# A change to a kernel

A Trainium2 kernel in Tile. Each change is traced through the code before it is run; then its result is given, and at the end why.

## The inputs

From the reference program:

~~~python
D_MODEL = 1024
BATCH = 1
SEQ = 256
DEPTH = 2
N_A_LAYERS = DEPTH // 2
N_B_LAYERS = DEPTH - N_A_LAYERS
HEAD_DIM = 64
A_HEADS = D_MODEL // (2 * HEAD_DIM)
A_VDIM = 2 * HEAD_DIM
A_QK_WIDTH = A_HEADS * 2 * HEAD_DIM
A_V_WIDTH = A_HEADS * A_VDIM
B_HEADS = D_MODEL // HEAD_DIM
B_WIDTH = B_HEADS * HEAD_DIM
FFN_HIDDEN = 256 * ((8 * D_MODEL // 3 + 255) // 256)
BLOCK_Q = 128
NUM_BUCKETS = 32
MAX_DISTANCE = 128
N_MOD = 9
EPS = 1e-6
DEPTH_2 = 1
N_MEM = 256
SC_WIDTH = D_MODEL
SC_KERNEL = 3
CF_WIDTH = D_MODEL
CF_KERNEL = 31
XA_HEADS = 4
XA_HEAD_DIM = D_MODEL // XA_HEADS
PEER_HEADS = 8
PEER_NKEYS = 128
PEER_TOPK = 16
PEER_QDIM = 256
PEER_HALF = PEER_QDIM // 2
PEER_EXPERTS = PEER_NKEYS * PEER_NKEYS
PEER_CHUNK = 128
IN_COLS = 3 * SC_WIDTH + 2 * CF_WIDTH + 2 * D_MODEL
_drawn_inputs = setup_inputs
def setup_inputs(seed=0):
    out = dict(first_inputs(seed))
    for name, value in second_inputs(seed + 1).items():
        if name != "x":
            out[name + "_2"] = value
    return out
def setup_inputs(seed=0):
    import zlib
    import numpy as np
    out = dict(_drawn_inputs(seed))
    spreads = {}
    factors = {'norm_g': 3.036,
     'a_lambda': 4.542,
     'a_subln_g': 3.97,
     'kv_ada_b': 3.365,
     'kv_norm_g': 4.913,
     'cf_b_pw1_2': 4.069,
     'cf_conv_b_2': 2.688,
     'cf_ln_g_2': 3.91,
     'cf_ln_b_2': 4.441,
     'cf_b_pw2_2': 3.095,
     'norm_xa_g_2': 8.0,
     'norm_mem_g_2': 7.204,
     'final_norm_g_2': 8.036,
     'norm_peer_g_2': 8.0,
     'peer_u_2': 2.673}
    for name, (base, spread) in spreads.items():
        noise = np.random.default_rng([zlib.crc32(name.encode()), seed]).standard_normal(out[name].shape)
        drawn = base * np.exp(spread * noise) if base else spread * noise
        out[name] = __import__('jax').numpy.asarray(drawn.astype(out[name].dtype))
    for name, factor in factors.items():
        out[name] = (out[name] * factor).astype(out[name].dtype)
    return out
~~~

## The kernel

This version passes the check below. Parts that the changes do not touch are left out, as marked.

~~~python
import math
from contextlib import ExitStack, nullcontext
import numpy as np
import concourse.bass as bass
import concourse.tile as tile
from concourse import mybir
from concourse._compat import with_exitstack
F32 = mybir.dt.float32
F32R = mybir.dt.float32r
BF16 = mybir.dt.bfloat16
U32 = mybir.dt.uint32
AF = mybir.ActivationFunctionType
ALU = mybir.AluOpType
PSUM = bass.MemoryType.PSUM
D = 1024
T = 256
KT = 8
FH = 2816
FKT = FH // 128
TE = T + 2
EPS = 1e-6
BIG = 1e30
NEG = -3.0e38
NB = 32
LAM0 = 0.8 - 0.6 * math.exp(-0.3 * 0)
VEC = {}
_n = 0
for _name, _cnt in (
    ("norm_g", 48), ("ada_b", 144), ("kv_ada_b", 16), ("kv_norm_g", 8), ("final_g", 8),
    ("norm_mix_g_2", 8), ("cf_b_pw1_2", 16), ("sc_conv_w_2", 24), ("cf_conv_w_2", 248),
    ("cf_conv_b_2", 8), ("cf_ln_g_2", 8), ("cf_ln_b_2", 8), ("cf_b_pw2_2", 8),
    ("norm_xa_g_2", 8), ("norm_mem_g_2", 8), ("norm_peer_g_2", 8), ("a_subln_g", 1),
):
    VEC[_name] = (_n, _cnt)
    _n += _cnt
NVEC = _n
def t5_bucket(rel):
    n = np.maximum(rel, 0)
    me = NB // 2
    nf = np.maximum(n, 1).astype(np.float32)
    large = me + (np.log(nf / me) / math.log(128 / me) * (NB - me)).astype(np.int32)
    return np.where(n < me, n, np.minimum(large, NB - 1))
@with_exitstack
def forward(ctx: ExitStack, tc: tile.TileContext, io, out, tap=None):
    nc = tc.nc
    pe, act, dve, pool, sync = nc.tensor, nc.scalar, nc.vector, nc.gpsimd, nc.sync
    const = ctx.enter_context(tc.tile_pool(name="const", bufs=1))
    xp = ctx.enter_context(tc.tile_pool(name="xp", bufs=1))
    hp = ctx.enter_context(tc.tile_pool(name="hp", bufs=1))
    ps = ctx.enter_context(tc.tile_pool(name="ps", bufs=4, space=PSUM))
    wkp = [None]
    BANKS = {"mm": 3, "lg": 2, "pt": 1, "po": 2}
    def bank(tag, shape):
        return ps.tile(shape, F32, tag=tag, name=tag, bufs=BANKS[tag])
    def mm_bank(shape):
        return bank("mm", shape)
    def work(tag, shape, dt=F32, bufs=2, pool_=None):
        return (pool_ or wkp[0]).tile(shape, dt, tag=tag, name=tag, bufs=bufs)
    cst = const.tile([128, 4, 128], F32, name="cst")
    vec = const.tile([128, NVEC], F32, name="vec")
    xT = xp.tile([128, KT, T], F32, name="xT")
    ones0 = const.tile([128, 256], F32, name="ones0")
    ones = ones0[:, 0:128]
    eps_c = const.tile([128, 1], F32, name="eps_c")
    dve.memset(ones0, 0.0)
    dve.memset(ones, 1.0)
    dve.memset(eps_c, EPS)
    ident, flip, tri, iota = (cst[:, i, :] for i in range(4))
    def v(name, i=0, n=1):
        c = VEC[name][0] + i
        return vec[:, c:c + n]
    class Weights:
        def __init__(self, pool_, raw_bufs, bufs):
            self.p, self.rb, self.b = pool_, raw_bufs, bufs
            self.raw = None
        def pieces(self, src, n=2048, whole=(), loads=1):
            raw = self.p.tile([128, 2048], F32, tag="raw", name="raw", bufs=self.rb)
            for i in range(loads):
                c = slice(i * n // loads, (i + 1) * n // loads)
                last_load[0] = sync.dma_start(out=raw[:, c], in_=src[:, c])
            o = 0
            while o < n:
                m = min(1024, n - o)
                yield (raw[:, o:o + m],) if o // 1024 in whole else self.split(raw[:, o:o + m], m)
                o += m
        def split(self, r, m):
            hi = self.p.tile([128, 1024], F32R, tag="whi", name="whi", bufs=self.b)
            lo = self.p.tile([128, 1024], F32R, tag="wlo", name="wlo", bufs=self.b)
            act.activation(hi[:, :m], r, AF.Copy)
            last_split[0] = dve.tensor_tensor(lo[:, :m], r, hi[:, :m], op=ALU.subtract)
            return hi, lo
    background = []
    last_load = [None]
    last_split = [None]
    paced = [False]
    rate = [1.0, 0.0]
    def after(ref):
        return tc.issue_after(ref[0].ins) if ref[0] is not None else nullcontext()
    def step(n=1):
        for _ in range(n):
            while background:
                try:
                    with after(last_split) if paced[0] else nullcontext():
                        next(background[0])
                    break
                except StopIteration:
                    background.pop(0)
    def tick():
        rate[1] += rate[0]
        while rate[1] >= 1.0:
            rate[1] -= 1.0
            step()
    def mm3(o, a, b, start, stop):
        pe.matmul(o, a[0], b[0], start=start, stop=False)
        pe.matmul(o, a[0], b[1], start=False, stop=False)
        pe.matmul(o, a[1], b[0], start=False, stop=stop)
    def tok(h, k, a=0, b=T):
        return h[0][:, k, a:b], h[1][:, k, a:b]
    def blk(piece, k, n=128):
        return piece[0][:, k * n:(k + 1) * n], piece[1][:, k * n:(k + 1) * n]
    def split_into(pair_hi, pair_lo, src, func=AF.Copy, **kw):
        act.activation(pair_hi, src, func, **kw)
        dve.tensor_tensor(pair_lo, src, pair_hi, op=ALU.subtract)
    class Stat:
        def __init__(self, on_pe=False):
            self.ps = bank("po", [128, 2, 128])
            self.acc = None
            self.k = 0
            self.on_pe = on_pe
        def sum(self, sq, first, last_):
            for t in range(2):
                o, b = (self.ps, ones0) if first and t == 0 else (self.ps[:, t, :], ones)
                pe.matmul(o, sq[:, t * 128:(t + 1) * 128], b, start=first and t == 0,
                          stop=last_ and t == 1, skip_group_check=True)
        def add(self, ap, scale=1.0):
            sq = work("sq", [128, T], bufs=3)
            act.activation(sq, ap, AF.Square, scale=scale)
            self.k += 1
            if self.on_pe:
                self.sum(sq, self.k == 1, self.k == KT)
            elif self.k == KT:
                self.sum(self.acc, True, False)
                self.sum(sq, False, True)
            elif self.acc is None:
                self.acc = sq
            else:
                acc = work("sqa", [128, T], bufs=3)
                pool.tensor_tensor(acc, self.acc, sq, op=ALU.add)
                self.acc = acc
        def rstd(self):
            r = work("rstd", [128, 2], bufs=3)
            act.activation(r, self.ps[:, :, 0], AF.Sqrt, scale=1.0 / D, bias=eps_c)
            dve.reciprocal(r, r)
            return r
        def rstd_after(self, r1):
            r = work("rstd", [128, 2], bufs=3)
            dve.tensor_tensor(r, r1, r1, op=ALU.mult)
            dve.tensor_tensor(r, self.ps[:, :, 0], r, op=ALU.mult)
            act.activation(r, r, AF.Sqrt, scale=1.0 / D, bias=eps_c)
            dve.reciprocal(r, r)
            return r
    def along_row(r):
        o = bank("pt", [128, T])
        for t in range(2):
            pe.matmul(o[:, t * 128:(t + 1) * 128], r[:, t:t + 1].to_broadcast([128, 128]), ident,
                      start=True, stop=True)
        return o
    def h_tiles():
        return (hp.tile([128, KT, TE], F32R, tag="hhi", name="hi"), hp.tile([128, KT, TE], F32R, tag="hlo", name="lo"))
    class Norm:
        def __init__(self, a, b=None, h=None):
            self.a, self.b = a, b
            self.h = h_tiles() if h is None else h
            if b is not None and h is None:
                hi, lo = (t[:, :, T:TE] for t in self.h)
                bb = b.unsqueeze(2).to_broadcast([128, KT, 2])
                act.activation(hi, bb, AF.Copy)
                dve.tensor_tensor(lo, bb, hi, op=ALU.subtract)
        def add(self, k):
            hi, lo = tok(self.h, k)
            act.activation(hi, xT[:, k, :], AF.Copy, scale=self.a[:, k:k + 1])
            dve.scalar_tensor_tensor(lo, xT[:, k, :], self.a[:, k:k + 1], hi, op0=ALU.mult, op1=ALU.subtract)
        def scaled_by(self, st, r=None, scale=1.0):
            self.row = along_row(st.rstd() if r is None else r)
            self.row_s = const.tile([128, T], F32, tag="row", name="row", bufs=1)
            act.activation(self.row_s, self.row, AF.Copy, scale=scale)
            return self
        def pair(self, p0, p1, keep=None):
            n = T if self.b is None else TE
            o = [bank(t, [128, n]) for t in ("mm", "lg")]
            for k in range(KT):
                for oo, pp in zip(o, (p0, p1)):
                    mm3(oo, blk(pp, k), tok(self.h, k, 0, n), k == 0, k == KT - 1)
            self.scale(keep)
            res = []
# ... lines 196 to 204 left out
        def scale(self, keep=None, r=None):
            row = self.row if r is None else along_row(r)
            for k in range(KT):
                hi, lo = tok(self.h, k)
                t = work("nt", [128, T], bufs=3) if keep is None else keep[:, k, :]
                dve.scalar_tensor_tensor(t, xT[:, k, :], self.a[:, k:k + 1], row, op0=ALU.mult, op1=ALU.mult)
                if self.b is None:
                    split_into(hi, lo, t)
                else:
                    act.activation(hi, t, AF.Identity, bias=self.b[:, k:k + 1])
                    dve.scalar_tensor_tensor(lo, t, self.b[:, k:k + 1], hi, op0=ALU.add, op1=ALU.subtract)
    def fm_pair(p0, p1, h):
        o = [mm_bank([128, T]), mm_bank([128, T])]
        for k in range(KT):
            for oo, pp in zip(o, (p0, p1)):
                mm3(oo, blk(pp, k), tok(h, k), k == 0, k == KT - 1)
        return o
    def fm_one(p, h, h32=None, n=T):
        o = mm_bank([128, n])
        for k in range(KT):
            if len(p) == 1:
                pe.matmul(o, p[0][:, k * 128:(k + 1) * 128], h32[:, k, :], start=(k == 0), stop=(k == KT - 1))
                continue
            mm3(o, blk(p, k), tok(h, k, 0, n), k == 0, k == KT - 1)
        return o
    def proj_fm(W, name, h, consume, c0=0, c1=None, whole=(), h32=None, ahead=None, norm=None, wide=False):
        src = io[name]
        for c in range(c0, src.shape[0] if c1 is None else c1):
            late = (norm is not None) + (norm is not None or wide) if c == c0 else norm is not None and c == c0 + 1
            it = iter(ahead) if ahead and c == c0 else W.pieces(src[c], whole=() if late else whole)
            if norm is not None and c == c0:
                o = norm.pair(next(it), next(it), keep=h32)
            elif late:
                o = fm_pair(next(it), next(it), h)
            else:
                o = (fm_one(p, h, h32) for p in it)
            for i, oo in enumerate(o):
                consume(2 * c + i, oo)
            tick()
    def proj_tm(W, src, h, dst, scale=None):
        o = [mm_bank([128, T]), mm_bank([128, T])]
        it = W.pieces(src)
        for half in range(2):
            p = next(it)
            for kk in range(4):
                k = half * 4 + kk
                for t in range(2):
                    mm3(o[t], tok(h, k, t * 128, t * 128 + 128),
                        blk(p, kk, 256), k == 0, k == KT - 1)
        for t in range(2):
            act.activation(dst[:, t, :], o[t], AF.Copy, scale=1.0 if scale is None else scale[:, t:t + 1])
        tick()
    wsk = ExitStack()
    wp = wsk.enter_context(tc.tile_pool(name="wp", bufs=1))
    wkp[0] = wsk.enter_context(tc.tile_pool(name="wk", bufs=1))
    W = Weights(wp, 3, 4)
    xkv = wsk.enter_context(tc.tile_pool(name="xkv", bufs=1))
    xa_k = xkv.tile([128, KT, T], F32, name="xa_k")
    xa_v = xkv.tile([128, 2, D], F32, name="xa_v")
    first = ExitStack()
    adap = first.enter_context(tc.tile_pool(name="adap", bufs=1))
    msk = ExitStack()
    memp = msk.enter_context(tc.tile_pool(name="memp", bufs=1))
    act.preload_act_table(AF.Sqrt)
    memT = memp.tile([128, KT, T], F32, name="memT")
    for k in (0, 4):
        sync.dma_start(out=memT[:, k:k + 4, :], in_=io["memT"][:, k:k + 4, :])
        if k == 0:
            sync.dma_start(out=vec, in_=io["vec"])
    mods = {}
    def ada_part(src, chunk0, bias, name):
        acc = const.tile([128, KT], F32, name=f"acc_{name}")
        for c in range(4):
            raw = adap.tile([128, 2, D], F32, tag="araw", name="araw", bufs=2)
            with after(last_load):
                sync.dma_start(out=raw, in_=src[chunk0 + c])
            for i in range(2):
                with after(last_split):
                    dve.tensor_tensor_reduce(
                        out=raw[:, i, :], in0=raw[:, i, :], in1=cb, scale=1.0, scalar=0.0,
                        op0=ALU.mult, op1=ALU.add, accum_out=acc[:, 2 * c + i:2 * c + i + 1])
            if c < 3:
                yield
        m = const.tile([128, KT], F32, name=f"mod_{name}")
        dve.tensor_tensor(m, acc, bias, op=ALU.add)
        kind = name[-3:-1]
        if kind == "sc":
            g = v("kv_norm_g", 0, 8) if name[0] == "k" else v(
                "norm_g", (int(name[0]) * 3 + int(name[-1]) - 1) * 8, 8)
            dve.scalar_tensor_tensor(m, m, 1.0, g, op0=ALU.add, op1=ALU.mult)
        elif kind == "gt" and name[-1] != "2":
            dve.tensor_scalar(m, m, 0.5, None, op0=ALU.mult)
        mods[name] = m
        yield
    def ada_all():
        parts = [f"{k}{n}" for n in (1, 2, 3) for k in ("sh", "sc", "gt")]
        for layer in range(2):
            if layer == 1:
                for i, nm in enumerate(("k_sh1", "k_sc1")):
                    yield from ada_part(io["kv_ada"], 4 * i, v("kv_ada_b", 8 * i, 8), nm)
            for i, nm in enumerate(parts):
                yield from ada_part(io[f"ada{layer}"], 4 * i, v("ada_b", 72 * layer + 8 * i, 8),
                                    f"{layer}_{nm}")
    ada = ada_all()
    background.append(ada)
    def mod(name):
        while name not in mods:
            next(ada)
        return mods[name]
    gm_ = v("norm_mem_g_2", 0, 8)
    hm = [memp.tile([128, KT, T], F32R, name=n) for n in ("mhi", "mlo")]
    st = Stat(on_pe=True)
    for k in range(KT):
        st.add(memT[:, k, :])
        hi, lo = tok(hm, k)
        act.activation(hi, memT[:, k, :], AF.Copy, scale=gm_[:, k:k + 1])
        dve.scalar_tensor_tensor(lo, memT[:, k, :], gm_[:, k:k + 1], hi, op0=ALU.mult, op1=ALU.subtract)
    ahead = list(W.pieces(io["w_xk"][0], loads=2))
    sync.dma_start(out=cst, in_=io["cst"])
    cb = adap.tile([128, D], F32, name="cb")
    sync.dma_start(out=cb, in_=bass.AP(tensor=io["c"].tensor, offset=io["c"].offset, ap=[[0, 128], [1, D]]))
    rm = st.rstd()
    act.activation(cb, cb, AF.Silu)
    rm_row = memp.tile([128, T], F32, name="rm_row")
    act.activation(rm_row, along_row(rm), AF.Copy)
    def xa_k_evac(n, o):
        dve.tensor_tensor(xa_k[:, n, :], o, rm_row, op=ALU.mult)
    proj_fm(W, "w_xk", hm, xa_k_evac, wide=True, ahead=ahead)
    sync.dma_start(out=xT, in_=io["xT"])
    for c in range(4):
        proj_tm(W, io["w_xv"][c], hm, xa_v[:, :, c * 256:(c + 1) * 256], scale=rm)
    msk.close()
    rate[0] = 0.6
    st = Stat(on_pe=True)
    for k in range(KT):
        st.add(xT[:, k, :])
    def residual(n, o, s, st, norm):
        dve.scalar_tensor_tensor(xT[:, n, :], o, s, xT[:, n, :], op0=ALU.mult, op1=ALU.add)
        st.add(xT[:, n, :])
        norm.add(n)
    def ffn(f, norm, gate, following, more=None, done=False):
        with tc.tile_pool(name="ff", bufs=1) as fp:
            ghi = fp.tile([128, FKT, T], F32R, name="ghi")
            glo = fp.tile([128, FKT, T], F32R, name="glo")
            src = io[f"ffn_in{f}"]
            h = norm.h
            for j in range(FKT):
                if f == 0 and j in (4, 6, 8, 10, 12, 14):
                    next(beside)
                it = W.pieces(src[j])
                if j == 0 and not done:
                    og, ou = norm.pair(next(it), next(it))
                elif j < 2:
                    og, ou = fm_pair(next(it), next(it), h)
                else:
                    og = fm_one(next(it), h)
                    ou = fm_one(next(it), h)
                sg = work("sil", [128, T], bufs=2)
                act.activation(sg, og, AF.Silu)
                pr = work("pr", [128, T], bufs=2)
                dve.tensor_tensor(pr, sg, ou, op=ALU.mult)
                split_into(ghi[:, j, :], glo[:, j, :], pr)
                tick()
            tc.keep_in_program_order(act.preload_act_table(AF.Sqrt))
            s = mod(gate)
            st = Stat()
            nxt = following()
            src = io[f"ffn_out{f}"]
            def stream():
                for c in range(src.shape[0]):
                    for p in W.pieces(src[c]):
                        for k in range(8):
                            yield blk(p, k)
                    tick()
            wb = stream()
            for n in range(KT):
                o = mm_bank([128, T])
                for k in range(FKT):
                    mm3(o, next(wb), (ghi[:, k, :], glo[:, k, :]), k == 0, k == FKT - 1)
                residual(n, o, s[:, n:n + 1], st, nxt)
                if more is not None:
                    more.add(xT[:, n, :], scale=v("final_g", n))
        return st, nxt
    def norm_of(sc, sh):
        return Norm(mod(sc), mod(sh))
    ask = ExitStack()
    tbp = ask.enter_context(tc.tile_pool(name="tb", bufs=1))
    dram = ask.enter_context(tc.tile_pool(name="dr", bufs=1, space=bass.MemoryType.DRAM))
    TB = tbp.tile([128, 8, 256], F32, name="TB")
    nlam = tbp.tile([128, 1], F32, name="nlam")
    g08 = tbp.tile([128, 1], F32, name="g08")
    qz = [tbp.tile([128, 2, 256], F32, name=f"qz{i}") for i in range(4)]
    for t in qz:
        pool.memset(t[64:128, 0, :], 0.0)
        pool.memset(t[0:64, 1, :], 0.0)
    def prepare_bias():
        oh = tbp.tile([32, 384], F32, name="oh")
        rb = tbp.tile([32, 8], F32, name="rb")
        lamb = tbp.tile([128, 4, 64], F32, name="lamb")
        la = io["a_lambda"]
        pool.dma_start(out=oh, in_=io["t5"])
        pool.dma_start(out=rb, in_=io["rel_bias"])
        pool.dma_start(out=lamb, in_=bass.AP(tensor=la.tensor, offset=la.offset, ap=[[0, 128], [64, 4], [1, 64]]))
        mrow = tbp.tile([8, 384], F32, name="mrow")
        pool.memset(mrow[:, 0:256], 0.0)
        pool.memset(mrow[:, 256:384], BIG)
        yield
        pf = bank("lg", [8, 384])
        pe.matmul(pf, rb, oh, start=True, stop=True)
        dve.scalar_tensor_tensor(mrow, pf, -1.0, mrow, op0=ALU.mult, op1=ALU.add)
        line = dram.tile([8, 384], F32, name="line")
        pool.dma_start(out=line, in_=mrow)
        for q in range(4):
            yield
            rows = dram.tile([2, 128, 384], F32, name=f"rows{q}")
            pool.dma_start(out=rows, in_=line[2 * q:2 * q + 2, :].unsqueeze(1).to_broadcast([2, 128, 384]))
            pool.dma_start(out=TB[:, 2 * q:2 * q + 2, :],
                           in_=bass.AP(tensor=rows.tensor, offset=rows.offset + 127,
                                       ap=[[383, 128], [128 * 384, 2], [1, 256]]))
        yield
        lj = tbp.tile([128, 64], F32, name="lj")
        ls = tbp.tile([128, 2], F32, name="ls")
# ... lines 427 to 429 left out
        dve.tensor_scalar(g08, v("a_subln_g"), 1.0 - LAM0, None, op0=ALU.mult)
        yield
        act.activation(ls, ls, AF.Exp)
        dve.tensor_tensor(nlam, ls[:, 1:2], ls[:, 0:1], op=ALU.subtract)
        dve.tensor_scalar(nlam, nlam, -LAM0, None, op0=ALU.add)
        yield
    norm = norm_of("0_sc1", "0_sh1")
    norm.scale(r=st.rstd())
    beside = prepare_bias()
    next(beside)
    st, norm = ffn(0, norm, "0_gt1", lambda: norm_of("0_sc2", "0_sh2"), done=True)
    if tap:
        tap("x_ffn0", xT)
    next(beside)
    rate[0] = 0.4
    with tc.tile_pool(name="aa", bufs=1) as ap_:
        h = norm.scaled_by(st).h
        V = ap_.tile([128, 2, D], F32, name="V")
        ohi = ap_.tile([128, 8, 256], F32R, name="ohi")
        olo = ap_.tile([128, 8, 256], F32R, name="olo")
        qk = {}
        def a_q(n, o):
            t = qz[n % 4]
            for m in range(2):
                rows = slice(m * 64, m * 64 + 64)
                act.activation(t[rows, m, :], o[rows, :], AF.Copy, scale=-0.125)
            qk["q", n] = t
        def a_k(n, o):
            t = ap_.tile([128, 256], F32, tag="kT", name="kT", bufs=4)
            act.activation(t, o, AF.Copy)
            qk["k", n] = t
        def a_head(hd, ss):
            qT, kT = qk.pop(("q", hd)), qk.pop(("k", hd))
            e = ap_.tile([128, 2, 384], F32, tag="e", name="e", bufs=2)
            nmx = ap_.tile([128, 4], F32, tag="nmx", name="nmx", bufs=2)
            s = ap_.tile([128, 4], F32, tag="sm", name="sm", bufs=2)
            for m in range(2):
                lg = bank("lg", [128, 384])
                pe.matmul(lg[:, 0:128], qT[:, m, 0:128], kT[:, 0:128], start=True, stop=True)
                pe.matmul(lg[:, 128:384], qT[:, m, 128:256], kT, start=True, stop=True)
                for t, (a, b) in enumerate(((0, 128), (128, 384))):
                    c = 2 * m + t
                    dve.tensor_tensor_reduce(
# ... lines 473 to 478 left out
            rs = ap_.tile([128, 4], F32, tag="rs", name="rs", bufs=2)
            dve.reciprocal(rs, s)
            dve.tensor_scalar(rs[:, 2:4], rs[:, 2:4], nlam, None, op0=ALU.mult)
            w = ap_.tile([128, 384], F32, tag="w", name="w", bufs=2)
            for t, (a, b) in enumerate(((0, 128), (128, 384))):
                dve.tensor_scalar(e[:, 1, a:b], e[:, 1, a:b], rs[:, 2 + t:3 + t], None, op0=ALU.mult)
                dve.scalar_tensor_tensor(w[:, a:b], e[:, 0, a:b], rs[:, t:t + 1], e[:, 1, a:b],
# ... lines 486 to 489 left out
            wT = ap_.tile([128, 384], F32, tag="wT", name="wT", bufs=2)
            act.activation(wT, pt, AF.Copy)
            po = bank("po", [128, 2, 128])
            cols = slice(hd * 128, hd * 128 + 128)
            pe.matmul(po[:, 0, :], wT[:, 0:128], V[:, 0, cols], start=True, stop=True)
            pe.matmul(po[:, 1, :], wT[:, 128:256], V[:, 0, cols], start=True, stop=False)
            pe.matmul(po[:, 1, :], wT[:, 256:384], V[:, 1, cols], start=False, stop=True)
            o = ap_.tile([128, 2, 128], F32, tag="on", name="on", bufs=4)
            act.activation(o, po, AF.Copy)
            for t in range(2):
                jk = work("sq", [128, T], bufs=3)
                act.activation(jk[:, :128], o[:, t, :], AF.Square, accum_out=ss[:, (hd % 2) * 2 + t:(hd % 2) * 2 + t + 1])
            return o
        def a_out(hd, o, rr):
            for t in range(2):
                c = (hd % 2) * 2 + t
                dve.tensor_scalar(o[:, t, :], o[:, t, :], rr[:, c:c + 1], None, op0=ALU.mult)
            pt = bank("po", [128, 256])
            for t in range(2):
                pe.transpose(pt[:, t * 128:(t + 1) * 128], o[:, t, :], ident)
            act.activation(ohi[:, hd, :], pt, AF.Copy, scale=g08)
            dve.scalar_tensor_tensor(olo[:, hd, :], pt, g08, ohi[:, hd, :], op0=ALU.mult, op1=ALU.subtract)
        def a_v(c):
            proj_tm(W, io["a_v"][c], h, V[:, :, c * 256:(c + 1) * 256])
        late = []
        for g in range(4):
            proj_fm(W, "a_q", h, a_q, g, g + 1, norm=norm if g == 0 else None)
            proj_fm(W, "a_k", h, a_k, g, g + 1, wide=(g == 0))
            if g == 0:
                a_v(0)
            if g < 3:
                a_v(g + 1)
            ss = ap_.tile([128, 4], F32, tag="ss", name="ss", bufs=2)
# ... lines 523 to 527 left out
            rr = ap_.tile([128, 4], F32, tag="rr", name="rr", bufs=2)
# ... lines 529 to 533 left out
        s = mod("0_gt2")
        st = Stat()
        norm = norm_of("0_sc3", "0_sh3")
        proj_fm(W, "a_w_o", (ohi, olo), lambda n, o: residual(n, o, s[:, n:n + 1], st, norm))
    ask.close()
    if tap:
        tap("x_attn0", xT)
    rate[0] = 0.56
    st, norm = ffn(1, norm.scaled_by(st), "0_gt3", lambda: norm_of("k_sc1", "k_sh1"))
    rate[0] = 0.4
    if tap:
        tap("x_l0", xT)
    bsk = ExitStack()
    bp = bsk.enter_context(tc.tile_pool(name="bp", bufs=1))
    kA = bp.tile([128, 16, T], F32, name="kA")
    vB = bp.tile([128, 2, D], F32, name="vB")
    FN = bp.tile([16, T], F32, name="FN")
    pool.memset(kA[64:128], 0.0)
    pool.memset(kA[64:66], 1.0)
    r = st.rstd()
    with tc.tile_pool(name="kvp", bufs=1) as kp:
        hk = norm.scaled_by(st, r).h
        fg = kp.tile([128, KT, 16], F32, name="fg")
        fgh = kp.tile([128, KT, 16], F32R, name="fgh")
        fgl = kp.tile([128, KT, 16], F32R, name="fgl")
        fb = kp.tile([16, 1], F32, name="fb")
        sync.dma_start(out=fg, in_=io["fgate_w"])
        sync.dma_start(out=fb, in_=io["fgate_b"])
        split_into(fgh, fgl, fg)
        def k_evac(n, o):
            for i in range(2):
                act.activation(kA[0:64, 2 * n + i, :], o[64 * i:64 * i + 64, :], AF.Copy)
        proj_fm(W, "kv_k", hk, k_evac, norm=norm)
        z = mm_bank([16, T])
        for k in range(KT):
            mm3(z, (fgh[:, k, :], fgl[:, k, :]), tok(hk, k), k == 0, k == KT - 1)
        zb = kp.tile([16, T], F32, name="zb")
        dve.tensor_scalar(zb, z, fb, None, op0=ALU.add)
        az = kp.tile([16, T], F32, name="az")
        act.activation(az, zb, AF.Abs)
        act.activation(az, az, AF.Exp, scale=-1.0)
        act.activation(az, az, AF.Ln, bias=1.0)
        dve.scalar_tensor_tensor(zb, zb, 0.0, az, op0=ALU.min, op1=ALU.subtract)
        lft = kp.tile([128, 2, 16], F32, name="lft")
        pl = bank("lg", [128, 2, 16])
# ... lines 579 to 581 left out
        pc = bank("lg", [16, T])
        pe.matmul(pc[:, 0:128], lft[:, 0, :], tri, start=True, stop=True)
        pe.matmul(pc[:, 128:256], lft[:, 0, :], ones, start=True, stop=False)
        pe.matmul(pc[:, 128:256], lft[:, 1, :], tri, start=False, stop=True)
        FT = kp.tile([16, T], F32, name="FT")
        dve.tensor_copy(FT, pc)
        dve.tensor_scalar(FN, pc, -1.0, None, op0=ALU.mult)
        sync.dma_start(out=kA[64:65, :, :], in_=FT)
        for c in range(4):
            proj_tm(W, io["kv_v"][c], hk, vB[:, :, c * 256:(c + 1) * 256])
    norm = Norm(mod("1_sc1"), mod("1_sh1"), h=norm.h)
    norm.scale(r=r)
    rate[0] = 0.6
    st, norm = ffn(2, norm, "1_gt1", lambda: norm_of("1_sc2", "1_sh2"), done=True)
    rate[0] = 0.4
    if tap:
        tap("x_ffn2", xT)
        tap("FN", FN)
    with tc.tile_pool(name="ba", bufs=1) as ap_:
        h = norm.scaled_by(st).h
        ohi = ap_.tile([128, KT, 256], F32R, name="bohi")
        olo = ap_.tile([128, KT, 256], F32R, name="bolo")
        mask = ap_.tile([128, 256], F32, name="mask")
        pool.memset(mask[:, 0:128], 0.0)
        dve.tensor_tensor(mask[:, 128:256], tri, ident, op=ALU.subtract)
        dve.tensor_scalar(mask[:, 128:256], mask[:, 128:256], BIG, None, op0=ALU.mult)
        qA = ap_.tile([128, 16, T], F32, name="qA")
        pool.memset(qA[64:128], 0.0)
        pool.memset(qA[64:66], 1.0)
        sync.dma_start(out=qA[65:66, :, :], in_=FN)
        def b_q(n, o):
            for i in range(2):
                act.activation(qA[0:64, 2 * n + i, :], o[64 * i:64 * i + 64, :], AF.Copy, scale=-0.125)
        def b_pair(n):
            po = bank("po", [128, 2, 2, 128])
            o = ap_.tile([128, 2, 128], F32, tag="on", name="on", bufs=2)
            cols = slice(n * 128, n * 128 + 128)
            for i in range(2):
                hd = 2 * n + i
                lg = bank("lg", [128, 384])
                pe.matmul(lg[:, 0:128], qA[:, hd, 0:128], kA[:, hd, 0:128], start=True, stop=True)
                pe.matmul(lg[:, 128:384], qA[:, hd, 128:256], kA[:, hd, :], start=True, stop=True)
                e = ap_.tile([128, 384], F32, tag="e", name="e", bufs=3)
                nmx = ap_.tile([128, 2], F32, tag="nmx", name="nmx", bufs=3)
                s_ = ap_.tile([128, 2], F32, tag="sm", name="sm", bufs=3)
                for t, (a, b) in enumerate(((0, 128), (128, 384))):
                    dve.tensor_tensor_reduce(
                        out=e[:, a:b], in0=lg[:, a:b], in1=mask[:, 128 - a if t == 0 else 0:256], scale=1.0, scalar=BIG,
# ... lines 630 to 636 left out
                wT = ap_.tile([128, 384], F32, tag="wT", name="wT", bufs=2)
                act.activation(wT, pt, AF.Copy)
                pe.matmul(po[:, i, 0, :], wT[:, 0:128], vB[:, 0, cols], start=True, stop=True)
                pe.matmul(po[:, i, 1, :], wT[:, 128:256], vB[:, 0, cols], start=True, stop=False)
                pe.matmul(po[:, i, 1, :], wT[:, 256:384], vB[:, 1, cols], start=False, stop=True)
                d = slice(i * 64, i * 64 + 64)
                for t in range(2):
                    dve.tensor_scalar(o[:, t, d], po[:, i, t, d], s_[:, t:t + 1], None, op0=ALU.mult)
            pt = bank("po", [128, 256])
            for t in range(2):
                pe.transpose(pt[:, t * 128:(t + 1) * 128], o[:, t, :], ident)
            act.activation(ohi[:, n, :], pt, AF.Copy)
            dve.tensor_tensor(olo[:, n, :], pt, ohi[:, n, :], op=ALU.subtract)
        for g in range(4):
            proj_fm(W, "b_w_q", h, b_q, g, g + 1, norm=norm if g == 0 else None, wide=(g == 1))
            b_pair(2 * g)
            b_pair(2 * g + 1)
        tc.keep_in_program_order(act.preload_act_table(AF.Sqrt))
        s = mod("1_gt2")
        st = Stat()
        norm = norm_of("1_sc3", "1_sh3")
        proj_fm(W, "b_w_o", (ohi, olo), lambda n, o: residual(n, o, s[:, n:n + 1], st, norm))
    bsk.close()
    if tap:
        tap("x_attn1", xT)
    gfm = const.tile([128, KT], F32, name="gfm")
    dve.tensor_tensor(gfm, v("final_g", 0, 8), v("norm_mix_g_2", 0, 8), op=ALU.mult)
    rate[0] = 0.2
    norm.scaled_by(st)
    st2 = Stat()
    st, norm = ffn(3, norm, "1_gt3", lambda: Norm(gfm), more=st2)
    rate[0] = 1.0
    first.close()
    background.clear()
# ... lines 671 to 673 left out
    def residual2(n, o, st, norm):
        dve.tensor_tensor(xT[:, n, :], o, xT[:, n, :], op=ALU.add)
        st.add(xT[:, n, :])
        norm.add(n)
    with tc.tile_pool(name="cv", bufs=1) as cp:
        h32 = cp.tile([128, KT, T], F32, name="h32")
        h = norm.scaled_by(st, r12).h
        cf = cp.tile([128, KT, 288], F32, name="cf")
        cfc = cp.tile([128, KT, T], F32, name="cfc")
        scx = cp.tile([128, KT, 258], F32, name="scx")
        gsc = cp.tile([128, KT, T], F32, name="gsc")
        gcf = cp.tile([128, KT, T], F32, name="gcf")
        pool.memset(cf[:, :, 0:30], 0.0)
        pool.memset(scx[:, :, 0:2], 0.0)
        ready = [0]
        def conv_cf():
            for i0 in range(0, KT, 2):
                while i0 + 1 >= ready[0]:
                    yield
                for j in range(31):
                    for i in (i0, i0 + 1):
                        w, o = v("cf_conv_w_2", i * 31 + j), cfc[:, i, :]
                        if j == 0:
                            dve.tensor_scalar(o, cf[:, i, 0:T], w, v("cf_conv_b_2", i), op0=ALU.mult, op1=ALU.add)
                            continue
                        dve.scalar_tensor_tensor(o, cf[:, i, j:j + T], w, o, op0=ALU.mult, op1=ALU.add)
                        yield
        held = {}
        def cf_evac(n, o):
            i = n // 2
            if n % 2 == 0:
                held["a"] = o
                return
            sg = work("sil", [128, T], bufs=2)
            act.activation(sg, o, AF.Sigmoid, bias=v("cf_b_pw1_2", 8 + i))
            dve.scalar_tensor_tensor(cf[:, i, 30:30 + T], held["a"], v("cf_b_pw1_2", i), sg,
                                     op0=ALU.add, op1=ALU.mult)
            ready[0] = i + 1
            step(4)
        def scx_evac(n, o):
            i = n // 2
            if n % 2 == 0:
                t = work("pr", [128, T], bufs=2)
                act.activation(t, o, AF.Copy)
                held["c"] = t
                return
            dve.tensor_tensor(scx[:, i, 2:2 + T], held["c"], o, op=ALU.mult)
            step(6)
        yhi = cp.tile([128, KT, T], F32R, tag="phi", name="yhi", bufs=2)
        ylo = cp.tile([128, KT, T], F32R, tag="plo", name="ylo", bufs=2)
        def scb_evac(i, o):
            t = cp.tile([128, T], F32, tag="sct", name="sct", bufs=2)
            act.activation(t, scx[:, i, 0:T], AF.Copy, scale=v("sc_conv_w_2", i * 3))
            for j in (1, 2):
                dve.scalar_tensor_tensor(t, scx[:, i, j:j + T], v("sc_conv_w_2", i * 3 + j), t,
                                         op0=ALU.mult, op1=ALU.add)
            dve.tensor_tensor(t, t, o, op=ALU.mult)
            split_into(yhi[:, i, :], ylo[:, i, :], t)
            step(4)
        def gate_evac(n, o):
            act.activation((gsc if n < 8 else gcf)[:, n % 8, :], o, AF.Sigmoid)
            step(4)
        conv = conv_cf()
        background.append(conv)
        proj_fm(W, "w_cf", h, cf_evac, norm=norm, h32=h32)
        proj_fm(W, "w_scx", h, scx_evac, whole=(1,), h32=h32)
        proj_fm(W, "w_scb", h, scb_evac, whole=(1,), h32=h32)
        proj_fm(W, "w_gate", h, gate_evac, 0, 4, whole=(1,), h32=h32)
        proj_fm(W, "w_gate", h, gate_evac, 4, 8)
        def sc_out(n, o):
            dve.tensor_tensor(gsc[:, n, :], gsc[:, n, :], o, op=ALU.mult)
            step(4)
        for _ in conv:
# ... lines 747 to 751 left out
        mu = cp.tile([128, T], F32, name="mu")
        act.activation(mu, pm, AF.Copy, scale=1.0 / D)
        st = Stat(on_pe=True)
        for i in range(KT):
            dve.tensor_tensor(cfc[:, i, :], cfc[:, i, :], mu, op=ALU.subtract)
            st.add(cfc[:, i, :])
        r = along_row(st.rstd())
        chi = cp.tile([128, KT, T], F32R, tag="phi", name="chi", bufs=2)
        clo = cp.tile([128, KT, T], F32R, tag="plo", name="clo", bufs=2)
        for i in range(KT):
            t = work("nt", [128, T], bufs=3)
            dve.tensor_tensor(t, cfc[:, i, :], r, op=ALU.mult)
            act.activation(cfc[:, i, :], t, AF.Silu, scale=v("cf_ln_g_2", i), bias=v("cf_ln_b_2", i))
            split_into(chi[:, i, :], clo[:, i, :], cfc[:, i, :])
        proj_fm(W, "sc_w_out", (yhi, ylo), sc_out)
        mhi = cp.tile([128, KT, T], F32R, tag="phi", name="mhi", bufs=2)
        mlo = cp.tile([128, KT, T], F32R, tag="plo", name="mlo", bufs=2)
# ... lines 769 to 773 left out
        def pw2(n, o):
            dve.scalar_tensor_tensor(gcf[:, n, :], o, v("cf_b_pw2_2", n), gcf[:, n, :], op0=ALU.add, op1=ALU.mult)
            dve.tensor_tensor(gcf[:, n, :], gcf[:, n, :], gsc[:, n, :], op=ALU.add)
            split_into(mhi[:, n, :], mlo[:, n, :], gcf[:, n, :])
        proj_fm(W, "cf_w_pw2", (chi, clo), pw2, wide=True)
        st = Stat()
# ... lines 780 to 785 left out
    with tc.tile_pool(name="xa", bufs=1) as ap_:
        pw = ctx.enter_context(tc.tile_pool(name="pw", bufs=1, side="right"))
        ohi = ap_.tile([128, KT, 256], F32R, name="xohi")
        olo = ap_.tile([128, KT, 256], F32R, name="xolo")
        qs = {}
        def x_q(n, o):
            t = ap_.tile([128, 256], F32, tag="qT", name="qT", bufs=4)
            dve.tensor_tensor(t, o, norm.row_s, op=ALU.mult)
            qs[n] = t
        def x_head(hd):
# ... lines 796 to 800 left out
            nmx = ap_.tile([128, 2], F32, tag="nmx", name="nmx", bufs=2)
            dve.tensor_reduce(nmx, lg, axis=mybir.AxisListType.X, op=ALU.max, negate=True)
            e = ap_.tile([128, 2, T], F32, tag="e", name="e", bufs=2)
            s_ = ap_.tile([128, 2], F32, tag="sm", name="sm", bufs=2)
# ... lines 805 to 813 left out
            wT = ap_.tile([128, 2, T], F32, tag="wT", name="wT", bufs=2)
# ... lines 815 to 825 left out
        st = Stat()
# ... lines 827 to 833 left out
    NI = 128
    MID = 64
    with tc.tile_pool(name="pe0", bufs=1) as p0:
        W = Weights(pw, 2, 3)
        S0 = p0.tile([128, MID, T], F32, name="S0")
        sel3 = p0.tile([128, 3, T], F32, name="sel3")
        def experts_u(e0, e1, evac):
            for c in range(e0 // 2, e1 // 2):
                for i, p in enumerate(W.pieces(io["peer_u"][c])):
                    evac(2 * c + i, fm_one(p, h))
        with tc.tile_pool(name="tk", bufs=1) as tk:
            wkp[0] = tk
            sk = tk.tile([128, 2, 128], F32, name="sk")
            sync.dma_start(out=sk, in_=io["subkeys"])
            SC = tk.tile([128, 2, 16, 128], F32, name="SC")
            tops = tk.tile([128, 2, 16, 16], F32, name="tops")
            topi = tk.tile([128, 2, 16, 16], U32, name="topi")
            todo = []
            qs = []
            def scores():
                n, q = qs.pop()
                pss = bank("lg", [128, 2, 128])
                for t in range(2):
                    pe.matmul(pss[:, t, :], q[:, t * 128:(t + 1) * 128], sk[:, n % 2, :], start=True, stop=True)
                act.activation(SC[:, :, n, :], pss, AF.Copy)
                todo.append(n)
            def q_evac(n, o):
                q = tk.tile([128, T], F32, tag="pq", name="pq", bufs=2)
                act.activation(q, o, AF.Copy)
                if qs:
                    scores()
                qs.append((n, q))
                step(1)
            def top16(src, val, idx):
                dve.max(out=val[:, 0:8], in_=src)
                dve.max_index(out=idx[:, 0:8], in_max=val[:, 0:8], in_values=src)
                dve.match_replace(out=src, in_to_replace=val[:, 0:8], in_values=src, imm_value=NEG)
                dve.max(out=val[:, 8:16], in_=src)
                dve.max_index(out=idx[:, 8:16], in_max=val[:, 8:16], in_values=src)
            def topk():
# ... lines 874 to 880 left out
                for t in range(2):
                    tv = tops[:, t].rearrange("p (h w) k -> p h w k", w=2)
                    ca = tk.tile([128, 8, 112], F32, tag="ca", name="ca", bufs=1)
# ... lines 884 to 890 left out
                    fs = tk.tile([128, 8, 16], F32, tag="fs", name="fs", bufs=1)
                    fi = tk.tile([128, 8, 16], U32, tag="fi", name="fi", bufs=1)
# ... lines 893 to 895 left out
                    topf = tk.tile([128, 16, 16], F32, tag="topf", name="topf", bufs=1)
                    dve.tensor_copy(topf, topi[:, t])
                    bits = tk.tile([128, 4, 8, 16], U32, tag="bits", name="bits", bufs=1)
# ... lines 899 to 901 left out
                    ab = tk.tile([128, 2, 8, 16], F32, tag="ab", name="ab", bufs=1)
# ... lines 903 to 907 left out
                    res = tk.tile([128, 3, 128], F32, tag="res", name="res", bufs=1)
                    tf = topf.rearrange("p (h w) k -> p h w k", w=2)
                    for which in range(2):
                        eq = tk.tile([128, 8, 16, 16], F32, tag="eq", name="eq", bufs=1)
# ... lines 912 to 922 left out
                    gs = tk.tile([128, 8], F32, tag="gs", name="gs", bufs=1)
# ... lines 924 to 936 left out
            def evac0(i, o):
                act.activation(S0[:, i, :], o, AF.Gelu)
                if qs:
                    scores()
                step(1)
# ... lines 942 to 947 left out
        with tc.tile_pool(name="pe1", bufs=1) as p1:
            wkp[0] = p1
            S1 = p1.tile([128, NI - MID, T], F32, name="S1")
            def group(g, m):
                pg = bank("lg", [128, 4, 128])
                for j in range(4):
                    t = 4 * g + j
                    A = p1.tile([128, 128], F32, tag="va", name="ohA", bufs=4)
                    B = p1.tile([128, 128], F32, tag="vb", name="ohB", bufs=4)
# ... lines 957 to 973 left out
            def evac1(i, o):
                tau = 4 * done[0]
                k = i - MID
                if tau < T:
                    act.activation(S1[:, k, tau:], o[:, tau:], AF.Gelu)
                if tau > 0:
                    t = work("sil", [128, T], bufs=1)
                    act.activation(t[:, :tau], o[:, :tau], AF.Gelu)
                    dve.tensor_tensor(S1[:, k, :tau], S1[:, k, :tau], t[:, :tau], op=ALU.mult)
                if done[0] < 64:
                    group(done[0], i + 1)
                    done[0] += 1
# ... lines 986 to 989 left out
            xtok = hp.tile([128, 2, D], F32, tag="hhi", name="xtok")
# ... lines 991 to 997 left out
            def values(e, t, ds, pq, p):
                st_, sp_ = e == 0, e == NI - 1
                for lh, rh, s0, s1 in ((pq[0], p[0], st_, False), (pq[0], p[1], False, False),
                                       (pq[1], p[0], False, sp_)):
                    for d in ds:
                        pe.matmul(acc[t][d], lh, rh[:, d * 512:(d + 1) * 512], start=s0, stop=s1)
            def products(e, t):
                a = S0[:, e, :] if e < MID else S1[:, e - MID, :]
                ph = p1.tile([128, 128], F32R, tag="va", name="vph", bufs=4)
                pl = p1.tile([128, 128], F32R, tag="vb", name="vpl", bufs=4)
                split_into(ph, pl, a[:, t * 128:(t + 1) * 128])
                return ph, pl
            LAST = 2
# ... lines 1011 to 1019 left out
            fin = W.p.tile([128, D], F32, tag="whi", name="fin", bufs=3)
# ... lines 1021 to 1023 left out
            jk = W.p.tile([128, D], F32, tag="wlo", name="jk", bufs=3)
            pq = {(e, t): products(e, t) for t in range(2) for e, _ in held}
            for t in range(2):
                y = W.p.tile([128, D], F32, tag="raw", name="y", bufs=2)[:, :D]
                s2 = p1.tile([128, 4], F32, tag="s2", name="s2", bufs=2)
# ... lines 1029 to 1044 left out
def _cols(a):
    a = np.asarray(a)
    return np.ascontiguousarray(a.reshape(-1, 128).T)
def _fm(w):
    n = w.shape[1]
    a = w.reshape(8, 128, n // 256, 2, 128).transpose(2, 1, 3, 0, 4)
    return np.ascontiguousarray(a).reshape(n // 256, 128, 2048)
def _tm(w):
    n = w.shape[1]
    a = w.reshape(8, 128, n // 256, 256).transpose(2, 1, 0, 3)
    return np.ascontiguousarray(a).reshape(n // 256, 128, 2048)
def _pairs(a, b):
    k, n = a.shape
    w = np.stack([a.reshape(k, n // 128, 128), b.reshape(k, n // 128, 128)], axis=2)
    return w.reshape(k, 2 * n)
def _ffn_out(w):
    a = w.reshape(FKT, 128, 8, 128).transpose(2, 0, 1, 3).reshape(8 * FKT // 16, 16, 128, 128)
    return np.ascontiguousarray(a.transpose(0, 2, 1, 3)).reshape(8 * FKT // 16, 128, 2048)
def _ada(w):
    n = w.shape[1]
    return np.ascontiguousarray(w.reshape(D, n // 256, 2, 128).transpose(1, 3, 2, 0))
# ... lines 1066 to 1118 left out
def program(arrays):
    import concourse.bacc as bacc
    nc = bacc.Bacc("TRN2", target_bir_lowering=False, num_devices=1)
    io = {n: nc.dram_tensor(n, a.shape, mybir.dt.from_np(a.dtype), kind="ExternalInput").ap()
          for n, a in arrays.items()}
    out = nc.dram_tensor("out", (T, D), F32, kind="ExternalOutput").ap()
    with tile.TileContext(nc) as tc:
        forward(tc, io, out)
    return nc
def kernel(**inputs):
    from concourse.bass_utils import run_bass_kernel_spmd
    arrays = layout(inputs)
    nc = program(arrays)
    r = run_bass_kernel_spmd(nc, [arrays], core_ids=[0])
    return r.results[0]["out"].reshape(1, T, D)
~~~

## The check

Each version is built for the chip and then run in the instruction-level simulator with its race detector on. The run must end, and the outputs must be finite and agree with the reference within bounds. A version can fail by a data race, a semaphore race, a deadlock, NaN or inf, wrong values, a read of memory that it has not written, or a refusal by the build. The simulator fills memory that was never written with NaN and refuses most reads of bytes that still belong to an earlier tile. Tile gives a tile its slot at its first write; tiles of one tag take their slots in the order in which the code first writes them, while other ready work may be reordered; a deadlock over slots is found when the kernel is built.

## Change 1, to the kernel above

~~~diff
--- before.py
+++ after.py
@@ -265,12 +265,16 @@
     adap = first.enter_context(tc.tile_pool(name="adap", bufs=1))
     msk = ExitStack()
     memp = msk.enter_context(tc.tile_pool(name="memp", bufs=1))
+    memT = memp.tile([128, KT, T], F32, name="memT")
+    gm_ = memp.tile([128, KT], F32, name="gm")
+    c0 = VEC["norm_mem_g_2"][0]
+    sync.dma_start(out=gm_, in_=io["vec"][:, c0:c0 + 8])
+    raw0 = W.p.tile([128, 2048], F32, tag="raw", name="raw", bufs=3)
+    r0, w0 = (a.rearrange("p (i k c) -> p i k c", i=2, c=128) for a in (raw0, io["w_xk"][0]))
+    for k in range(0, KT, 2):
+        sync.dma_start(out=memT[:, k:k + 2, :], in_=io["memT"][:, k:k + 2, :])
+        act.dma_start(out=r0[:, :, k:k + 2, :], in_=w0[:, :, k:k + 2, :])
     act.preload_act_table(AF.Sqrt)
-    memT = memp.tile([128, KT, T], F32, name="memT")
-    for k in (0, 4):
-        sync.dma_start(out=memT[:, k:k + 4, :], in_=io["memT"][:, k:k + 4, :])
-        if k == 0:
-            sync.dma_start(out=vec, in_=io["vec"])
     mods = {}
     def ada_part(src, chunk0, bias, name):
         acc = const.tile([128, KT], F32, name=f"acc_{name}")
@@ -311,31 +315,56 @@
         while name not in mods:
             next(ada)
         return mods[name]
-    gm_ = v("norm_mem_g_2", 0, 8)
     hm = [memp.tile([128, KT, T], F32R, name=n) for n in ("mhi", "mlo")]
-    st = Stat(on_pe=True)
-    for k in range(KT):
-        st.add(memT[:, k, :])
-        hi, lo = tok(hm, k)
-        act.activation(hi, memT[:, k, :], AF.Copy, scale=gm_[:, k:k + 1])
-        dve.scalar_tensor_tensor(lo, memT[:, k, :], gm_[:, k:k + 1], hi, op0=ALU.mult, op1=ALU.subtract)
-    ahead = list(W.pieces(io["w_xk"][0], loads=2))
-    sync.dma_start(out=cst, in_=io["cst"])
+    w0h, w0l = (memp.tile([128, 2, KT, 128], F32R, name=n) for n in ("w0h", "w0l"))
+    msq = memp.tile([128, KT, T], F32, name="msq")
+    def xa_k_evac(n, o):
+        act.activation(xa_k[:, n, :], o, AF.Copy)
+    o01 = [mm_bank([128, T]) for _ in range(2)]
+    for kk in range(0, KT, 2):
+        act.activation(w0h[:, :, kk:kk + 2, :], r0[:, :, kk:kk + 2, :], AF.Copy)
+        for k in (kk, kk + 1):
+            hi, lo = tok(hm, k)
+            act.activation(hi, memT[:, k, :], AF.Copy, scale=gm_[:, k:k + 1])
+            dve.scalar_tensor_tensor(lo, memT[:, k, :], gm_[:, k:k + 1], hi, op0=ALU.mult, op1=ALU.subtract)
+            if k == kk:
+                dve.tensor_tensor(w0l[:, :, kk:kk + 2, :], r0[:, :, kk:kk + 2, :], w0h[:, :, kk:kk + 2, :],
+                                  op=ALU.subtract)
+            for i in range(2):
+                mm3(o01[i], (w0h[:, i, k, :], w0l[:, i, k, :]), tok(hm, k), k == 0, k == KT - 1)
+    for n, o in enumerate(o01):
+        xa_k_evac(n, o)
     cb = adap.tile([128, D], F32, name="cb")
-    sync.dma_start(out=cb, in_=bass.AP(tensor=io["c"].tensor, offset=io["c"].offset, ap=[[0, 128], [1, D]]))
+    def beside_memory():
+        sync.dma_start(out=cb, in_=bass.AP(tensor=io["c"].tensor, offset=io["c"].offset, ap=[[0, 128], [1, D]]))
+        sync.dma_start(out=vec, in_=io["vec"])
+        yield
+        act.activation(cb, cb, AF.Silu)
+        sync.dma_start(out=cst, in_=io["cst"])
+        sync.dma_start(out=xT, in_=io["xT"])
+        for k in range(KT):
+            act.activation(msq[:, k, :], memT[:, k, :], AF.Square)
+            if k:
+                pool.tensor_tensor(msq[:, 0, :], msq[:, 0, :], msq[:, k, :], op=ALU.add)
+        yield
+    beside = beside_memory()
+    proj_fm(W, "w_xk", hm, xa_k_evac, 1, 2)
+    next(beside)
+    proj_fm(W, "w_xk", hm, xa_k_evac, 2, 3)
+    next(beside)
+    proj_fm(W, "w_xk", hm, xa_k_evac, 3, 4)
+    st = Stat()
+    st.sum(msq[:, 0, :], True, True)
     rm = st.rstd()
-    act.activation(cb, cb, AF.Silu)
     rm_row = memp.tile([128, T], F32, name="rm_row")
     act.activation(rm_row, along_row(rm), AF.Copy)
-    def xa_k_evac(n, o):
-        dve.tensor_tensor(xa_k[:, n, :], o, rm_row, op=ALU.mult)
-    proj_fm(W, "w_xk", hm, xa_k_evac, wide=True, ahead=ahead)
-    sync.dma_start(out=xT, in_=io["xT"])
+    for k in range(KT):
+        pool.tensor_tensor(xa_k[:, k, :], xa_k[:, k, :], rm_row, op=ALU.mult)
     for c in range(4):
         proj_tm(W, io["w_xv"][c], hm, xa_v[:, :, c * 256:(c + 1) * 256], scale=rm)
     msk.close()
     rate[0] = 0.6
-    st = Stat(on_pe=True)
+    st = Stat()
     for k in range(KT):
         st.add(xT[:, k, :])
     def residual(n, o, s, st, norm):
~~~

### Trace

1. The diff, hunk by hunk.
 - Hunk 1: `memT` moves up. `gm_` becomes its own [128, 8] tile in `memp`, loaded from `io["vec"]`. `raw0` (tag `raw`, 3 slots) is loaded in four pieces by `act.dma_start`, and `memT` in four by `sync`. The early `vec` load goes.
 - Hunk 2, head: `gm_ = v(...)`, the `Stat` over `memT`, `ahead` and the early `cst` load go. `w0h`, `w0l` and `msq` are added. Group 0 of `w_xk` is done by hand into two `mm` banks.
 - Hunk 2, middle: the `cb`, `vec`, `cst` and `xT` loads and the Silu of `cb` go into the generator `beside_memory`, advanced between calls of `proj_fm` for c = 1, 2, 3.
 - Hunk 2, tail: `st.sum(msq[:, 0, :], True, True)`, `rm_row`, then a Pool multiply of `xa_k`. The `Stat` over `xT` drops `on_pe`.

2. Are the new loads in shape? `raw0` is [128, 2048] and 2·8·128 = 2048, so `r0` is [128, 2, 8, 128]. For k = 0 the slice is [128, 2, 2, 128] on both sides, and for k = 6 it ends at 8. `io["w_xk"][0]` is [128, 2048] by `_fm`, in the order (half, k, column), the same split. For `memT`, k = 0, 2, 4, 6 cover all 8. A DMA issued from ACT is HWDGE and a plain copy, which the Trainium skill's DMA page allows. Shapes agree.

3. Does `gm_` hold what the loop needs? It is written by its own DMA from columns c0 to c0+8 before any read, and the tile is [128, 8]. `scale=gm_[:, k:k + 1]` then reads a written column. Closed by `sync.dma_start(out=gm_, ...)`.

4. Does the hand-made group compute the first two feature blocks? At kk = 0, ACT writes `w0h[:, :, 0:2, :]`. For k = 0 `hi` and `lo` are written, then `w0l[:, :, 0:2, :]` at `k == kk`, and then six matmuls follow. For k = 1 `w0l` is already written. At kk = 6, k = 7 carries `stop`. Operands are [128,128] and [128,256], the output 256 fp32 columns. The two accumulations lie in separate `mm` tiles, 2 of 3 slots, so neither start flag clears the other's bits. Evacuation is to `xa_k[:, 0]` and `[:, 1]`. Closed.

5. Is the statistic right? Six of the eight squares accumulate behind `if k:`, or rather seven: k = 0 is written in place and k = 1 to 7 are added into `msq[:, 0, :]`. With `first` and `last_` true, trip t = 0 multiplies by all 256 columns of `ones0` (128 ones, 128 zeros), with start. Trip t = 1 adds into `self.ps[:, 1, :]` against `ones`. `rstd` reads column 0 of each half: the sums for tokens 0–127 and 128–255. `along_row` needs `ident`, from `cst`, loaded in the second advance, which comes before. Closed.

6. Are the Pool operations legal? `msq`, `xa_k` and `rm_row` are all SBUF, so the rule that GpSimd cannot touch PSUM is not met. `xa_k` is now copied raw by ACT and multiplied by `rm_row` afterwards, the same product. Closed.

7. Is there room? `memp` grows by 8 KiB for `msq`, 16 KiB for `w0h` and `w0l`, and 32 bytes. It closes with `msk` before `ff` (44 KiB) opens, and the sum of the printed pools at this point is near 190 KiB. That stays below 208 KiB by more than 5 KiB.

8. Who writes `cb` before its first read? `cb = adap.tile(...)` is made just before `def beside_memory()`, and making it writes nothing. Its only first writer is `sync.dma_start(out=cb, ...)`, inside the generator, reached at the first `next(beside)`. That call stands after `proj_fm(W, "w_xk", hm, xa_k_evac, 1, 2)`. The question is whether that call reads `cb`.

9. `proj_fm` with c0 = 1, c1 = 2 runs one trip and ends it with `tick()`. `rate = [1.0, 0.0]` at this point; the first change of `rate[0]` is `rate[0] = 0.6`, after `msk.close()`. The hand-made group calls no `tick`. So `rate[1]` becomes 1.0, the `while` runs once, and `step()` calls `next(background[0])`. `background` holds `ada`, appended in unchanged lines above.

10. `ada` starts layer 0, `0_sh1`, c = 0: it loads `araw` and then issues, for i = 0 and 1, `dve.tensor_tensor_reduce(... in0=raw[:, i, :], in1=cb, ...)`. This is traced before the DMA into `cb`, so the tracked dependency is a later write after this read, never a write for this read to wait on. `after(last_split)` only queues it behind an earlier VectorE instruction and brings no order with the DMA. Nothing else writes `cb`. The read is of 4 KiB per partition that no instruction has written.

11. Did the old order avoid it? There the `cb` load and `act.activation(cb, cb, AF.Silu)` both stood before the first `proj_fm` on `w_xk`, hence before the first `tick`. The removal took that order away.

12. Do the later ticks fare better? The tick of c = 2 comes after the first `next(beside)` but before the second, so part c = 1 of `0_sh1` reads `c` without Silu. That alone would give finite wrong values in `mod_0_sh1`. The tick of c = 3 reads the finished `cb`. The fourth step, in `proj_tm`, reads `v("ada_b")`, and `vec` was loaded by then.

13. Does the `Stat()` over `xT` hold? `xT` is loaded in the second advance. The first `sq` is kept until k = 1's addition, and then `sqa` tiles alternate over 3 slots, as `residual` uses them. At k = 7 `self.sum` takes both. Closed.

14. Weighing. The first tick's read of `cb` occurs on every schedule and comes before the un-activated read of step 12. If it went on, NaN would spread through `acc_0_sh1`; the read itself is met first. A refusal at build of a read on a tile with no slot is possible but rests on no printed line. The forecast is a read of memory never written.

Verdict before the run: it reads memory that it has not written, or goes out of bounds (chance of passing: 3 in 100).

### Result

The version read memory that it had not written, or went out of bounds.

~~~text
RuntimeError: Attempt to read data for sbuf tensor cb_186 (id: 21) accessed memory that's uninitialized
~~~

## Trying a fix

Steps 8 to 10 found it: `cb_186` is `cb`, read by `ada` in the first `tick()`. Step 12 adds the read without Silu. The repair keeps `ada` out of `background` until the second `next(beside)`; that cures both reads and leaves the deferred loads in place.

~~~diff
--- before.py
+++ after.py
@@ -311,5 +311,4 @@
                                     f"{layer}_{nm}")
     ada = ada_all()
-    background.append(ada)
     def mod(name):
         while name not in mods:
@@ -353,4 +352,5 @@
     proj_fm(W, "w_xk", hm, xa_k_evac, 2, 3)
     next(beside)
+    background.append(ada)
     proj_fm(W, "w_xk", hm, xa_k_evac, 3, 4)
     st = Stat()
~~~

With `background` empty, `step()` does nothing in the ticks of c = 1 and 2. The first reduction is then traced after the load and the Silu of `cb`, so it waits for both. Five steps of `ada` run before `norm_of`, instead of seven; `mod` draws the missing three of the eight that `0_sh1` and `0_sc1` need. No space is added. The remaining risk is a second fault, hidden so far, in the new group or statistic. Chance of passing: 90 in 100.

The patched version passed the check.

The run confirms that holding `ada` back until both advances of `beside` cures the read, with the patched version not run on a chip. It does not test the c = 2 read without Silu on its own. The reductions of the first two steps need this order; their `araw` loads do not read `cb`, but the same step of `ada` issues them, so they move later too. Given up are the two `ada` steps beside groups 1 and 2; `mod` draws the missing steps later. The deferred loads stay, and no other printed place needs mending.

## Why change 1 failed

Tile orders accesses as the code traces them, and a generator's body is traced only when it is advanced. A read traced before the only writes of its tile has nothing to wait for.

In the passing kernel the load and the Silu of `cb` both stood before the first `proj_fm`, and so before any `tick()`.

A chip would be harmed too (not run): columns 0 and 1 of `acc_0_sh1` would be built from whatever bytes lay in that memory.

The trace in hindsight. Steps 8 to 10 decided it, and step 11 names the removed protection correctly.

Step 10 is false in "Nothing else writes `cb`": `act.activation(cb, cb, AF.Silu)` in the second advance writes it in place. That write is also later, so the finding stands.

Step 12's second fault, a tick at c = 2 reading `c` before Silu, is real by the code but was masked by the earlier stop. The patched version does not have it, since `ada` joins `background` only after both advances.

The result settles the doubt in step 14: the build did not refuse the read. Step 7's "near 190 KiB" was an estimate; the run got past space.

To carry over. When a write of a tile, be it a load or an in-place change, is moved into a generator, check that every read that needs its result is still traced after the advance that issues it. Include reads that other generators issue when a call advances them: here that means counting the ticks before each `next`.
